# A change to a kernel

A Trainium2 kernel in Tile. Each change is traced through the code before it is run; then its result is given, and at the end why.

## The inputs

From the reference program:

~~~python
D_MODEL = 1024
BATCH = 1
SEQ = 1024
DEPTH = 1
N_META = 16
CHUNK = 64
META_PAD = (-N_META) % CHUNK
GLA_H = 4
GLA_DK = D_MODEL // 2 // GLA_H
GLA_DV = D_MODEL // GLA_H
GLA_LR = 16
GLA_TAU = 16.0
ML_H = 4
ML_DK = D_MODEL // 2 // ML_H
ML_DV = D_MODEL // ML_H
ML_CONV = 4
ML_F_BIAS = 3.0
D_FF = ((8 * D_MODEL // 3) + 127) // 128 * 128
FFN_CONV = 3
EPS = 1e-6
GLA_QK = GLA_H * GLA_DK
GLA_V = GLA_H * GLA_DV
ML_QK = ML_H * ML_DK
ML_V = ML_H * ML_DV
IN_SIZES = (GLA_QK, GLA_QK, GLA_V, GLA_V, GLA_LR,
            ML_QK, ML_QK, ML_V, ML_V, ML_H, ML_H,
            D_MODEL, D_MODEL)
N_IN = sum(IN_SIZES)
kernel_name = 'hybrid_gla_mlstm_convffn_meta'
_drawn_inputs = setup_inputs
def setup_inputs(seed: int = 0) -> dict:
    key = jax.random.key(seed)
    ks = jax.random.split(key, 24)
    nrm = lambda k, shape, s: jax.random.normal(k, shape, jnp.float32) * s
    f_off = sum(IN_SIZES[:10])
    b_in = nrm(ks[4], (DEPTH, N_IN), 0.02)
    b_in = b_in.at[:, f_off:f_off + ML_H].add(ML_F_BIAS)
    return {
        'x': jax.random.normal(ks[0], (BATCH, SEQ, D_MODEL), jnp.float32),
        'meta': nrm(ks[1], (N_META, D_MODEL), 1.0),
        'norm_mix': 1.0 + nrm(ks[2], (DEPTH, D_MODEL), 0.02),
        'w_in': nrm(ks[3], (DEPTH, D_MODEL, N_IN), D_MODEL ** -0.5),
        'b_in': b_in,
        'gla_w_gate': nrm(ks[5], (DEPTH, GLA_LR, GLA_QK), GLA_LR ** -0.5),
        'gla_b_gate': nrm(ks[6], (DEPTH, GLA_QK), 0.02),
        'gla_norm': 1.0 + nrm(ks[7], (DEPTH, GLA_DV), 0.02),
        'ml_conv_w': nrm(ks[8], (DEPTH, ML_CONV, 2 * ML_QK), ML_CONV ** -0.5),
        'ml_conv_b': nrm(ks[9], (DEPTH, 2 * ML_QK), 0.02),
        'ml_norm': 1.0 + nrm(ks[10], (DEPTH, ML_V), 0.02),
        'w_branch_gla': nrm(ks[11], (DEPTH, GLA_V, D_MODEL), GLA_V ** -0.5),
        'w_branch_ml': nrm(ks[12], (DEPTH, ML_V, D_MODEL), ML_V ** -0.5),
        'w_out': nrm(ks[13], (DEPTH, D_MODEL, D_MODEL), D_MODEL ** -0.5),
        'norm_ffn': 1.0 + nrm(ks[14], (DEPTH, D_MODEL), 0.02),
        'ffn_w_up': nrm(ks[15], (DEPTH, D_MODEL, 2 * D_FF), D_MODEL ** -0.5),
        'ffn_conv_w': nrm(ks[16], (DEPTH, FFN_CONV, 2 * D_FF), FFN_CONV ** -0.5),
        'ffn_conv_b': nrm(ks[17], (DEPTH, 2 * D_FF), 0.02),
        'ffn_w_down': nrm(ks[18], (DEPTH, D_FF, D_MODEL), D_FF ** -0.5),
        'norm_final': 1.0 + nrm(ks[19], (D_MODEL,), 0.02),
    }
def setup_inputs(seed=0):
    import zlib
    import numpy as np
    out = dict(_drawn_inputs(seed))
    spreads = {}
    factors = {'norm_mix': 3.16,
     'gla_b_gate': 8.0,
     'gla_norm': 8.0,
     'ml_conv_b': 64.0,
     'ml_norm': 64.0,
     'norm_ffn': 11.501,
     'ffn_conv_b': 11.531,
     'norm_final': 8.065}
    for name, (base, spread) in spreads.items():
        noise = np.random.default_rng([zlib.crc32(name.encode()), seed]).standard_normal(out[name].shape)
        drawn = base * np.exp(spread * noise) if base else spread * noise
        out[name] = __import__('jax').numpy.asarray(drawn.astype(out[name].dtype))
    for name, factor in factors.items():
        out[name] = (out[name] * factor).astype(out[name].dtype)
    return out
~~~

## The kernel

This version passes the check below. Parts that the changes do not touch are left out, as marked.

~~~python
from contextlib import ExitStack
import concourse.bass as bass
import concourse.tile as tile
from concourse import mybir
from concourse._compat import with_exitstack
from concourse.masks import make_identity
F32 = mybir.dt.float32
F32R = mybir.dt.float32r
U8 = mybir.dt.uint8
AF = mybir.ActivationFunctionType
OP = mybir.AluOpType
PSUM = bass.MemoryType.PSUM
DRAM = bass.MemoryType.DRAM
P = 128
D = 1024
NM = 16
SEQ = 1024
T = NM + SEQ
NK = D // P
NP = SEQ + 2
T0 = NM - 2
NC = SEQ // P
H = 4
DV = 256
FF = 2816
NJ = FF // P
EPS = 1e-6
QS = float(P) ** -0.5
BIG = 1e30
O_GQ, O_GK, O_GV, O_GR, O_LR = 0, 512, 1024, 2048, 3072
O_MQ, O_MK, O_MV, O_MO, O_MI, O_MF, O_GA, O_GB = 3088, 3600, 4112, 5136, 6160, 6164, 6168, 7192
TH_ALL = [(0, 348), (348, 346), (694, 346)]
TH_POST = [(0, 342), (342, 342), (684, 342)]
@with_exitstack
def hybrid_kernel(ctx, tc, x, meta, norm_mix, w_in, b_in, gla_w_gate, gla_b_gate, gla_norm,
# ... lines 36 to 41 left out
    def rowb(ap, off, n):
        return bass.AP(tensor=ap.tensor, offset=ap.offset + off, ap=[[0, P], [1, n]])
    def hp(n):
        return tc.high_priority(offset=n)
    const = ctx.enter_context(tc.tile_pool(name="const", bufs=1))
    dram = ctx.enter_context(tc.tile_pool(name="dram", bufs=1, space=DRAM))
    r1 = ctx.enter_context(tc.tile_pool(name="r1", bufs=1))
    wctx = ctx.enter_context(ExitStack())
    wp = wctx.enter_context(tc.tile_pool(name="wp", bufs=3))
    heads_ctx = ctx.enter_context(ExitStack())
    hd = heads_ctx.enter_context(tc.tile_pool(name="hd", bufs=1, side="right"))
    ps_ctx = heads_ctx.enter_context(ExitStack())
    ps = ps_ctx.enter_context(tc.tile_pool(name="ps", bufs=1, space=PSUM))
    ident = const.tile([P, P], F32, name="ident")
    make_identity(nc, ident)
    epsb = const.tile([P, 1], F32, name="epsb")
    nc.vector.memset(epsb, EPS)
    one1 = const.tile([P, 1], F32, name="one1")
    nc.vector.memset(one1, 1.0)
    mhalf = const.tile([P, 1], F32, name="mhalf")
    nc.vector.memset(mhalf, -0.5)
    def rstd_of(ss, n, w, pool, name):
        v = pool.tile([P, w], F32, name=name + "v", tag="rv", bufs=4)
        nc.vector.tensor_scalar(v, ss, 1.0 / n, EPS, OP.mult, OP.add)
        r = pool.tile([P, w], F32, name=name + "r", tag="rr", bufs=4)
        nc.gpsimd.tensor_tensor(r, v, mhalf.to_broadcast([P, w]), OP.pow)
        return r
    def prep(src, shape, name, pad=None, eng=None):
        raw = wp.tile(shape, F32, name="wr_" + name, tag="wr", bufs=2)
        if pad:
            nc.gpsimd.memset(raw, 0.0)
        for sl, ap in src:
            nc.sync.dma_start(sl(raw), ap)
        wH = wp.tile(shape, F32R, name="wH_" + name, tag="wH")
        wL = wp.tile(shape, F32R, name="wL_" + name, tag="wL")
        nc.scalar.activation(wH, raw, AF.Copy)
        (eng or nc.gpsimd).tensor_tensor(wL, raw, wH.bitcast(F32), OP.subtract)
        return wH, wL
    def wsrc(w, k0, nk, n0, n):
        return [(lambda r: r, w[k0 * P:(k0 + nk) * P, n0:n0 + n].rearrange("(k p) n -> p k n", p=P))]
    class Units:
        def __init__(self):
            self.specs, self.got, self.done = [], {}, 0
        def add(self, src, shape, name, pad=None, eng=None):
            self.specs.append((src, shape, name, pad, eng))
            return len(self.specs) - 1
        def get(self, u, ahead=2):
            while self.done <= min(u + ahead, len(self.specs) - 1):
                with hp(PRI_W if self.done > 2 else 1):
                    self.got[self.done] = prep(*self.specs[self.done])
                self.done += 1
            return self.got[u]
    PRI_W, PRI_E = 2500, 2500
    U = Units()
    def proj_cm(u, thirds, base, evac):
        wH, wL = U.get(u, 2 if u > 2 else 0)
        for t0, n in thirds:
            pt = ps.tile([P, 512], F32, name=f"pj{u}_{t0}", tag="pj", bufs=3)
            i = 0
            for k in range(NK):
                for a, b in ((wH, xH), (wH, xL), (wL, xH)):
                    nc.tensor.matmul(pt[:, :n], a[:, k, :], b[:, k, base + t0:base + t0 + n],
                                     start=(i == 0), stop=(i == 3 * NK - 1))
                    i += 1
            with hp(PRI_E):
                evac(pt[:, :n], t0, n)
            yield
    def together(*gens):
        gens = list(gens)
        while gens:
            for g in list(gens):
                try:
                    next(g)
                except StopIteration:
                    gens.remove(g)
                    continue
                yield
    def proj_v(us, bB, vt):
        for u in us:
            U.get(u)
        for c in range(NC + 1):
            t0 = 0 if c == 0 else NM + P * (c - 1)
            n = NM if c == 0 else P
            pt = ps.tile([P, 512], F32, name=f"pv{us[0]}_{c}", tag="pj", bufs=3)
            i = 0
            for k in range(NK):
                wH, wL = U.got[us[k // 4]]
                for a, b in ((xH, wH), (xH, wL), (xL, wH)):
                    nc.tensor.matmul(pt[:, :DV], a[:, k, t0:t0 + P], b[:, k % 4, :],
# ... lines 131 to 135 left out
    def u_cm(w, n0, name):
        return U.add(wsrc(w, 0, NK, n0, P), [P, NK, P], name)
    def u_v(n0, name):
        return [U.add(wsrc(w_in, 4 * g, 4, n0, DV), [P, 4, DV], f"{name}{g}") for g in range(2)]
    uk, uq, uv, ur, uga, ugb = {}, {}, {}, {}, {}, {}
# ... lines 141 to 153 left out
    def gate_units(s):
        h = s % 4
        o = (O_GR if s < 4 else O_MO) + DV * h
        ur[s] = [u_cm(w_in, o + P * j, f"r{s}_{j}") for j in range(2)]
# ... lines 158 to 165 left out
    xH = r1.tile([P, NK, T], F32R, name="xH", tag="RH")
    xL = r1.tile([P, NK, T], F32R, name="xL", tag="RL")
    gmix = hd.tile([P, D], F32, name="gmix", tag="bc")
    xts = []
    for i in range(NC + 1):
        n = NM if i == 0 else P
        tag, bufs = [("w", 5), ("q", 2), ("k", 2)][(i >= 5) + (i >= 7)]
        xt = hd.tile([P, T], F32, name=f"xt{i}", tag=tag, bufs=bufs)
# ... lines 174 to 179 left out
    for i in range(NC + 1):
        n = NM if i == 0 else P
        c0 = 0 if i == 0 else NM + P * (i - 1)
        xt = xts[i]
        ss = hd.tile([P, 1], F32, name=f"xss{i}", tag="ss1", bufs=3)
        junk = hd.tile([P, T], F32, name=f"xj{i}", tag="of", bufs=1)
        nc.scalar.activation(junk[:n, :D], xt[:n, :D], AF.Square, accum_out=ss[:n])
        v = hd.tile([P, 1], F32, name=f"xv{i}", tag="xv", bufs=3)
        nc.vector.tensor_scalar(v[:n], ss[:n], 1.0 / D, EPS, OP.mult, OP.add)
        rs = hd.tile([P, 1], F32, name=f"xr{i}", tag="xr", bufs=3)
        nc.gpsimd.tensor_tensor(rs[:n], v[:n], mhalf[:n], OP.pow)
        nc.vector.scalar_tensor_tensor(xt[:n, :D], xt[:n, :D], rs[:n], gmix[:n], OP.mult, OP.mult)
        for g in range(2):
            tp = ps.tile([P, 4, P], F32, name=f"xtp{i}_{g}", tag="s", bufs=3)
# ... lines 194 to 196 left out
            h4 = xH[:, 4 * g:4 * g + 4, c0:c0 + n]
            nc.scalar.activation(h4, tp[:, :, :n], AF.Copy)
            nc.vector.tensor_tensor(xL[:, 4 * g:4 * g + 4, c0:c0 + n], tp[:, :, :n], h4.bitcast(F32), OP.subtract)
    va = hd.tile([P, T], F32, name="va", tag="w", bufs=5)[:, :P]
# ... lines 201 to 208 left out
    C_GQ, C_GK, C_GR, C_MQ, C_MK, C_MO, C_GA, C_GB, C_GN, C_CW, C_CB, C_MN, C_NF = at
    col = const.tile([P, row], F32, name="col")
    tp = ps.tile([P, 512], F32, name="coltp", tag="s", bufs=3)
# ... lines 212 to 214 left out
    vf = hd.tile([P, T], F32, name="vf", tag="w", bufs=5)[:88, :2 * P].rearrange("p (a b) -> p a b", b=P)
# ... lines 216 to 218 left out
    fc = const.tile([P, 4, 44], F32, name="fc")
    for i in range(2):
        tp = ps.tile([P, 512], F32, name=f"ftp{i}", tag="s", bufs=3)
        nc.tensor.transpose(tp[:, :88], vf[:, i, :], ident[:88, :88])
        nc.vector.tensor_copy(fc[:, 2 * i:2 * i + 2, :].rearrange("p a b -> p (a b)"), tp[:, :88])
    def cc(i):
        return col[:, i:i + 1]
    bsm = const.tile([P, 1], F32, name="bsm")
    nc.vector.memset(bsm, 0.0)
    nc.vector.memset(bsm[0:32], 1.0)
    for p0, off, n in ((0, O_LR, 16), (32, O_MI, 4), (64, O_MF, 4)):
        nc.scalar.dma_start(bsm[p0:p0 + n], bass.AP(tensor=b_in.tensor, offset=b_in.offset + off, ap=[[1, n], [1, 1]]))
    wg = hd.tile([NM + 1, 512], F32, name="wg")
    nc.scalar.dma_start(wg[0:16, :], gla_w_gate[0])
    nc.scalar.dma_start(wg[16:17, :], gla_b_gate)
    rmask = hd.tile([P, T], F32, name="rmask")
    nc.gpsimd.memset(rmask, 1.0)
    nc.gpsimd.memset(rmask[:, 0:1], 0.0)
    nc.gpsimd.memset(rmask[:, NM:].rearrange("p (n w) -> p n w", w=P)[:, :, 0:1], 0.0)
    lmask = {}
    for b in (32, 16, 8, 4, 2, 1):
        mf = hd.tile([P, T], F32, name=f"mf{b}", tag="w", bufs=5)[:, :P]
# ... lines 241 to 248 left out
        mu = hd.tile([P, P], U8, name=f"mu{b}")
        nc.vector.tensor_copy(mu, mf)
        lmask[b] = mu
    mu = hd.tile([P, P], U8, name="mu0")
    nc.vector.tensor_copy(mu, ident)
    lmask[0] = mu
    big = hd.tile([P, P], F32, name="big")
# ... lines 256 to 258 left out
    osc = {(g, p): dram.tile([NK, P, NP], F32, name=f"osc{g}{p}") for g in "gm" for p in "HL"}
    gsc = {g: dram.tile([NK, P, NP], F32, name=f"gsc{g}") for g in "ab"}
    rsc = dram.tile([2, H, T], F32, name="rsc")
    heads = {}
    def head_proj(s):
        h = s % 4
        hh = heads[s] = {}
        bB = hd.tile([P, DV], F32, name=f"bB{s}", tag="bB", bufs=2)
        nc.sync.dma_start(bB, rowb(b_in, (O_GV if s < 4 else O_MV) + DV * h, DV))
        kT = hd.tile([P, T + 3], F32, name=f"kT{s}", tag="k", bufs=2)
        qT = hd.tile([P, T + 3], F32, name=f"qT{s}", tag="q", bufs=2)
        hh["k"], hh["q"] = kT, qT
        if s < 4:
            pk = proj_cm(uk[s], TH_ALL, 0, lambda p, t0, n: nc.scalar.activation(
                kT[:, t0:t0 + n], p, AF.Identity, bias=cc(C_GK + h)))
            pq = proj_cm(uq[s], TH_POST, T0, lambda p, t0, n: nc.scalar.activation(
                qT[:, t0:t0 + n], p, AF.Identity, bias=cc(C_GQ + h), scale=QS))
            if s == 0:
                yield from together(pk, pq, proj_cm(uk["lr"], TH_ALL, 0, lambda p, t0, n: nc.scalar.activation(
                    raw_s[0:96, t0:t0 + n], p[0:96, :], AF.Identity, bias=bsm[0:96])))
            else:
                yield from pk
# ... lines 281 to 286 left out
        vt = hd.tile([P, NC + 1, DV + 1], F32, name=f"v{s}", tag="v", bufs=2)
# ... lines 288 to 291 left out
    def gate_proj(s):
        hh = heads[s]
        hh["r"] = []
        for j in range(2):
            r = hd.tile([P, NP], F32, name=f"r{s}_{j}", tag="r", bufs=2)
            c = (C_GR if s < 4 else C_MO) + 2 * (s % 4) + j
            hh["r"].append(r)
            yield from proj_cm(ur[s][j], TH_POST, T0, lambda p, t0, n, r=r, c=c: nc.scalar.activation(
                r[:, t0:t0 + n], p, AF.Identity, bias=cc(c)))
    def merge_gate(which, j):
        u = (uga if which == "a" else ugb)[j]
        c = (C_GA if which == "a" else C_GB) + j
        st = wp.tile([P, T], F32, name=f"g{which}{j}", tag="gst", bufs=1)
        yield from proj_cm(u, TH_POST, T0, lambda p, t0, n: nc.scalar.activation(
            st[:, t0:t0 + n], p, AF.Identity, bias=cc(c)))
        nc.sync.dma_start(gsc[which][j], st[:, :NP])
    raw_s = hd.tile([P, T], F32, name="raw_s", tag="raw", bufs=1)
    tcol = hd.tile([P, NC + 1, 4, 4], F32, name="tcol")
    def wtile(name):
        return hd.tile([P, T], F32, name=name, tag="w", bufs=5)
    def chunks(t):
        return t.rearrange("p (n w) -> p n w", w=P)
    def small_rows():
        li, f = raw_s[32:36], raw_s[64:68]
        w1, w2, st = wtile("sr1"), wtile("sr2"), wtile("srst")
# ... lines 317 to 319 left out
        nc.scalar.activation(e, e, AF.Exp, scale=-1.0)
# ... lines 321 to 328 left out
        F = w2[r32]
# ... lines 330 to 334 left out
        M = w2[0:4]
# ... lines 336 to 357 left out
        for g in range(3):
            tp = ps.tile([P, 4, P], F32, name=f"rtp{g}", tag="s", bufs=3)
# ... lines 360 to 371 left out
    def post(s, o, om, sc, ncols, last):
# ... lines 373 to 384 left out
        for j in range(2):
            r = hh["r"][j]
            of = hd.tile([P, T], F32, name=f"of{s}_{j}", tag="of", bufs=1)
            for gi in range(2):
                tp = ps.tile([P, 4, P], F32, name=f"ot{s}_{j}_{gi}", tag="s", bufs=3)
# ... lines 390 to 396 left out
            tp = ps.tile([P, 4, P], F32, name=f"otm{s}_{j}", tag="s", bufs=3)
            nc.tensor.transpose(tp[:, 0, :2], om[:, j * P:(j + 1) * P], ident[:2, :2])
            nc.vector.scalar_tensor_tensor(of[:, 0:2], tp[:, 0, :2], ncols[j], r[:, 0:2], OP.mult, OP.mult)
            oH = hd.tile([P, NP], F32R, name=f"oH{s}_{j}", tag="oH", bufs=1)
# ... lines 401 to 405 left out
    A = hd.tile([P, NC, P], F32, name="A", tag="A", bufs=1)
    nc.gpsimd.memset(A, 0.0)
    def state(name):
        return hd.tile([P, DV + 1], F32, name=name, tag="S", bufs=4)
    def gla(s):
        h = s
        hh = heads[s]
        kT, qT, vt = hh["k"], hh["q"], hh["v"]
        kv, qv = kT[:, NM:T], qT[:, 2:NP]
        def lv(t, b):
            return t.rearrange("p (n h w) -> p n h w", h=2, w=b)
        def scores(lt, rt, b):
            for g in range(2):
                pt = ps.tile([P, 4, P], F32, name=f"sc{s}_{b}_{g}", tag="s", bufs=3)
                for i in range(4):
                    c = 4 * g + i
                    nc.tensor.matmul(pt[:, i, :], lt[:, P * c:P * (c + 1)], rt[:, P * c:P * (c + 1)], start=True, stop=True)
                if b == 64:
                    nc.scalar.activation(A[0:64, 4 * g:4 * g + 4, 64:128], pt[0:64, :, 64:128], AF.Copy)
                else:
                    nc.vector.copy_predicated(A[:, 4 * g:4 * g + 4, :], lmask[b][:, None, :].to_broadcast([P, 4, P]), pt)
        scores(kv, qv, 0)
        yield
        la = wtile(f"la{s}")
        pre = []
        for t0, n in TH_ALL:
            pt = ps.tile([P, 512], F32, name=f"pre{s}_{t0}", tag="s", bufs=3)
            nc.tensor.matmul(pt[:, :n], wg[:, P * h:P * (h + 1)], raw_s[0:NM + 1, t0:t0 + n], start=True, stop=True)
            pre.append((pt, la[:, t0:t0 + n], n))
        for pt, l, n in pre:
            nc.scalar.activation(l, pt[:, :n], AF.Abs)
        nc.scalar.activation(la, la, AF.Exp, scale=-1.0)
        nc.scalar.activation(la, la, AF.Ln, bias=one1)
        for pt, l, n in pre:
            nc.vector.scalar_tensor_tensor(l, pt[:, :n], 0.0, l, OP.min, OP.subtract)
        bc = hd.tile([P, T], F32, name=f"bc{s}", tag="bc")
# ... lines 442 to 444 left out
        def level(b):
            pk = wtile(f"pk{s}_{b}")
            pv = lv(pk[:, :SEQ], b)
            n = SEQ // (2 * b)
            if b == 1:
                nc.scalar.activation(pv[:, :, 1, :], lv(la[:, NM:], 1)[:, :, 1, :], AF.Exp, scale=1.0 / 16)
                nc.gpsimd.tensor_copy(pv[:, :, 0, :], lv(kv, 1)[:, :, 0, :])
            else:
                b4 = lv(bcv, b)
                ref = b4[:, :, 0, b - 1:b].to_broadcast([P, n, b])
                nc.vector.tensor_tensor(pv[:, :, 0, :], ref, b4[:, :, 0, :], OP.subtract)
                nc.vector.tensor_tensor(pv[:, :, 1, :], b4[:, :, 1, :], ref, OP.subtract)
                nc.scalar.activation(pk[:, :SEQ], pk[:, :SEQ], AF.Exp, scale=1.0 / 16)
                nc.gpsimd.tensor_tensor(pv[:, :, 0, :], pv[:, :, 0, :], lv(kv, b)[:, :, 0, :], OP.mult)
            nc.vector.tensor_tensor(pv[:, :, 1, :], pv[:, :, 1, :], lv(qv, b)[:, :, 1, :], OP.mult)
            return pk
        pk = level(1)
        yield
        yield
        for b in (2, 4, 8, 16, 32, 64):
            nk = level(b)
            scores(pk, pk, b // 2)
            pk = nk
            yield
        kh = wtile(f"kh{s}")
# ... lines 470 to 472 left out
        nc.scalar.activation(kh, kh, AF.Exp, scale=1.0 / 16)
        nc.vector.tensor_tensor(kh, kh, kT[:, :T], OP.mult)
        k14 = hd.tile([P, NM], F32, name=f"k14{s}", tag="k14", bufs=2)
# ... lines 476 to 479 left out
        dl = hd.tile([P, NC], F32, name=f"dl{s}", tag="dl", bufs=2)
        nc.scalar.activation(dl, bl.rearrange("p n w -> p (n w)"), AF.Exp, scale=1.0 / 16)
        scores(pk, pk, 64)
# ... lines 483 to 486 left out
        q2 = hd.tile([P, 2, 2], F32, name=f"q2{s}", tag="q2", bufs=2)
        nc.vector.memset(q2, 0.0)
        nc.vector.tensor_copy(q2[:, 0, 0:1], qT[:, 0:1])
        nc.vector.tensor_copy(q2[:, 1, 1:2], qT[:, 1:2])
        KT = hd.tile([P, T], F32, name=f"KT{s}", tag="of", bufs=1)
        K0 = hd.tile([NM, 2, P], F32, name=f"K0{s}", tag="K0", bufs=1)
        tp = ps.tile([P, 4, P], F32, name=f"k0t{s}", tag="s", bufs=3)
        nc.tensor.transpose(tp[:NM, 0, :], k14, ident)
        nc.tensor.transpose(tp[:NM, 1, :], kh[:, :NM], ident)
        nc.scalar.activation(K0, tp[:NM, 0:2, :], AF.Copy)
        for g in range(2):
            tp = ps.tile([P, 4, P], F32, name=f"kt{s}_{g}", tag="s", bufs=3)
# ... lines 499 to 503 left out
        def upd(c2):
            up = ps.tile([P, 2, DV], F32, name=f"up{s}_{c2}", tag="s", bufs=3)
            for i in range(2):
                c = 2 * c2 + i
                if c < NC - 1:
                    nc.tensor.matmul(up[:, i, :], KT[:, P * c:P * (c + 1)], vt[:, c + 1, :DV], start=True, stop=True)
            return up
        up = ps.tile([P, 2, DV], F32, name=f"u0{s}", tag="s", bufs=3)
        for i in range(2):
            nc.tensor.matmul(up[:, i, :], K0[:, i, :], vt[:NM, 0, :DV], start=True, stop=True)
        S14, S = state("S14"), state("S")
        nc.scalar.activation(S14[:, :DV], up[:, 0, :], AF.Copy)
        nc.scalar.activation(S[:, :DV], up[:, 1, :], AF.Copy)
        up = upd(0)
        om = hd.tile([2, DV + 1], F32, name=f"om{s}", tag="om", bufs=1)
        ss = hd.tile([P, NC + 1], F32, name=f"ss{s}", tag="ss", bufs=2)
        junk = hd.tile([P, DV], F32, name=f"junk{s}", tag="junk", bufs=1)
        nc.vector.memset(ss, 1.0)
        yield
        op = ps.tile([P, 2, DV], F32, name=f"omp{s}", tag="ot", bufs=2)
        nc.tensor.matmul(op[:2, 0, :], q2[:, 0, :], S14[:, :DV], start=True, stop=False)
        nc.tensor.matmul(op[:2, 0, :], q2[:, 1, :], S[:, :DV], start=False, stop=True)
# ... lines 526 to 528 left out
        def o(c):
            return oraw[c // 4][:, DV * (c % 4):DV * (c % 4 + 1)]
        for c2 in range(NC // 2):
            op = ps.tile([P, 2, DV], F32, name=f"op{s}_{c2}", tag="ot", bufs=2)
            nup = upd(c2 + 1) if c2 < NC // 2 - 1 else None
            st = []
            for i in range(2):
                c = 2 * c2 + i
                st.append(S)
                if c < NC - 1:
                    Sn = state(f"S{s}_{c}")
                    nc.vector.scalar_tensor_tensor(Sn[:, :DV], S[:, :DV], dl[:, c:c + 1], up[:, i, :], OP.mult, OP.add)
                    S = Sn
# ... lines 542 to 552 left out
        sc = rstd_of(ss, DV, NC + 1, hd, f"rs{s}")
        yield from post(s, o, om[:, :DV], sc, [cc(C_GN + j) for j in range(2)], last)
    def mlstm(s):
        h = s - 4
        hh = heads[s]
        vt = hh["v"]
        W1 = DV + 1
        MB = hd.tile([P, T], F32, name=f"MB{s}", tag="raw", bufs=1)
        nc.sync.dma_start(MB[:, :SEQ], rowb(rsc, h * T + NM, SEQ))
        WB = wtile(f"WB{s}")
        nc.sync.dma_start(WB[:, :SEQ], rowb(rsc, (H + h) * T + NM, SEQ))
        def conv(z, i, tag, name):
            y = hd.tile([P, T], F32, name=name, tag=tag, bufs=1)
            nc.scalar.activation(y, z[:, 3:3 + T], AF.Identity, bias=cc(C_CB + i), scale=cc(C_CW + 24 + i))
            for j in range(3):
                nc.vector.scalar_tensor_tensor(y, z[:, j:j + T], cc(C_CW + 8 * j + i), y, OP.mult, OP.add)
            return y
        kc = conv(hh["k"], 4 + h, "A", f"kc{s}")
        yield
        qc = conv(hh["q"], h, "bc", f"qc{s}")
# ... lines 573 to 575 left out
        kv, qv = kc[:, NM:], qc[:, NM:]
# ... lines 577 to 581 left out
        gp = hd.tile([P, NC], F32, name=f"gp{s}", tag="dl", bufs=2)
        nc.vector.tensor_copy(gp, chunks(WB[:, :SEQ])[:, :, P - 1])
        yield
        KT = hd.tile([P, T], F32, name=f"KT{s}", tag="of", bufs=1)
        K0 = hd.tile([NM, 2, P], F32, name=f"K0{s}", tag="K0", bufs=1)
        tp = ps.tile([P, 4, P], F32, name=f"k0t{s}", tag="s", bufs=3)
        nc.tensor.transpose(tp[:NM, 0, :], kc[:, :NM], ident)
        nc.vector.tensor_scalar(K0[:, 0, :], tp[:NM, 0, :], tcol[:NM, 0, 3, h:h + 1], None, OP.mult)
        nc.vector.tensor_scalar(K0[:, 1, :], tp[:NM, 0, :], tcol[:NM, 0, 1, h:h + 1], None, OP.mult)
        for g in range(2):
            tp = ps.tile([P, 4, P], F32, name=f"kt{s}_{g}", tag="s", bufs=3)
# ... lines 593 to 598 left out
        for g in range(2):
            pt = ps.tile([P, 4, P], F32, name=f"msc{s}_{g}", tag="s", bufs=3)
# ... lines 601 to 605 left out
        q2 = hd.tile([P, 2, 2], F32, name=f"q2{s}", tag="q2", bufs=2)
        nc.vector.memset(q2, 0.0)
        for i in range(2):
            nc.vector.tensor_scalar(q2[:, i, i:i + 1], qc[:, T0 + i:T0 + i + 1], QS, None, OP.mult)
# ... lines 610 to 612 left out
        def upd(c):
            if c >= NC - 1:
                return None
            up = ps.tile([P, 512], F32, name=f"up{s}_{c}", tag="s", bufs=3)
            nc.tensor.matmul(up[:, :W1], KT[:, P * c:P * (c + 1)], vt[:, c + 1, :], start=True, stop=True)
            return up
        st = []
        for i in range(2):
            up = ps.tile([P, 512], F32, name=f"u0{s}{i}", tag="s", bufs=3)
            nc.tensor.matmul(up[:, :W1], K0[:, i, :], vt[:NM, 0, :], start=True, stop=True)
            C = state(f"C{s}i{i}")
            nc.scalar.activation(C, up[:, :W1], AF.Copy)
            st.append(C)
        om = hd.tile([2, W1], F32, name=f"om{s}", tag="om", bufs=1)
        ss = hd.tile([P, NC + 1], F32, name=f"ss{s}", tag="ss", bufs=2)
        dn = hd.tile([P, NC + 1], F32, name=f"dn{s}", tag="dn", bufs=2)
        junk = hd.tile([P, DV], F32, name=f"junk{s}", tag="junk", bufs=1)
        nc.vector.memset(ss, 1.0)
        nc.vector.memset(dn, 1.0)
        up = upd(0)
        yield
        op = ps.tile([P, 512], F32, name=f"omp{s}", tag="ot", bufs=2)
        nc.tensor.matmul(op[:2, :W1], q2[:, 0, :], st[0], start=True, stop=False)
        nc.tensor.matmul(op[:2, :W1], q2[:, 1, :], st[1], start=False, stop=True)
# ... lines 637 to 639 left out
        C = st[1]
        oraw = [wtile(f"or{s}_{i}") for i in range(2)]
        def o(c):
            return oraw[c // 4][:, DV * (c % 4):DV * (c % 4 + 1)]
        for c in range(NC):
            op = ps.tile([P, 512], F32, name=f"op{s}_{c}", tag="ot", bufs=2)
            nup = upd(c + 1)
            Cp = C
            if up is not None:
                C = state(f"C{s}_{c}")
# ... lines 650 to 660 left out
        rc = hd.tile([P, NC + 1], F32, name=f"rc{s}", tag="rc", bufs=2)
# ... lines 662 to 664 left out
        sc = rstd_of(ss, DV, NC + 1, hd, f"rs{s}")
# ... lines 666 to 668 left out
    def advance():
        while side:
            try:
                next(side[0])
                return
            except StopIteration:
                side.pop(0)
    def main(gen):
        for _ in gen:
            advance()
# ... lines 679 to 693 left out
    r2 = mix_ctx.enter_context(tc.tile_pool(name="r2", bufs=1, side="right", reuse_waits="tile"))
    ps2 = ctx.enter_context(tc.tile_pool(name="ps2", bufs=1, space=PSUM, reuse_waits="tile"))
    def load_o(g, pool, tags, n):
        t = {}
        for p in "HL":
            t[p] = pool.tile([P, NK, n], F32R, name=f"o{g}{p}", tag=f"{tags}{p}")
        for k in range(NK):
            for p in "HL":
                nc.sync.dma_start(t[p][:, k, :NP].bitcast(F32), osc[g, p][k])
        return t["H"], t["L"]
# ... lines 704 to 706 left out
    def prod3(u, X, kouter, name):
        wH, wL = U.get(u)
        pt = ps2.tile([P, 3, 512], F32, name=name, tag="big", bufs=2)
        XH, XL = X
        order = [(k, i) for k in range(NK) for i in range(3)] if kouter else [(k, i) for i in range(3) for k in range(NK)]
        for k, i in order:
            t0, n = TH_POST[i]
            for a, b, j in ((wH, XH, 0), (wH, XL, 1), (wL, XH, 2)):
                nc.tensor.matmul(pt[:, i, :n], a[:, k, :], b[:, k, t0:t0 + n],
                                 start=(k == 0 and j == 0), stop=(k == NK - 1 and j == 2))
        return pt[:, :, :342]
    def th(t):
        return t[:, :NP].rearrange("p (a b) -> p a b", a=3)
    yg = [r2.tile([P, NP], F32, name=f"yg{j}", tag=f"Y{j}") for j in range(NK)]
# ... lines 721 to 727 left out
        pt = prod3(ubg[j], og, j < 2, f"bg{j}")
# ... lines 729 to 731 left out
    yH = r2.tile([P, NK, NP], F32R, name="yH", tag="OH")
    yL = r2.tile([P, NK, NP], F32R, name="yL", tag="OL")
    for j in range(NK):
        if j % 2:
            sb = r2.tile([P, NP], F32, name=f"sb{j}", tag="hn", bufs=1)
        else:
            sb = wp.tile([P, T], F32, name=f"sb{j}", tag="gst", bufs=1)[:, :NP]
        nc.sync.dma_start(sb, gsc["b"][j])
        nc.scalar.activation(sb, sb, AF.Sigmoid)
        pt = prod3(ubm[j], om_, j < 1, f"bm{j}")
# ... lines 742 to 749 left out
    for t in range(NC + 1):
        a = r2.tile([P, NP], F32, name=f"h{t}", tag=f"Y{t - 1}") if t else wp.tile([P, T], F32, name="h0", tag="gst", bufs=1)
# ... lines 752 to 756 left out
    hH = r1.tile([P, NK, T], F32R, name="hH", tag="RH")
    hL = r1.tile([P, NK, T], F32R, name="hL", tag="RL")
    hsc = dram.tile([NC, P, D], F32, name="hsc")
    hss = const.tile([P, NC + 1, 4], F32, name="hss")
    nc.vector.memset(hss, 0.0)
    def norm2a(t):
# ... lines 763 to 765 left out
        ss = const.tile([P, 1], F32, name=f"hs{t}", tag="hs", bufs=2)
        nc.vector.tensor_reduce(ss, hss[:, t, :], mybir.AxisListType.X, OP.add)
        v = const.tile([P, 1], F32, name=f"hv{t}", tag="hv", bufs=2)
        nc.vector.tensor_scalar(v, ss, 1.0 / D, EPS, OP.mult, OP.add)
        rs = const.tile([P, 1], F32, name=f"hr{t}", tag="hr", bufs=2)
        nc.gpsimd.tensor_tensor(rs, v, mhalf, OP.pow)
        hn = r2.tile([P, NP], F32, name=f"hn{t}", tag="hn", bufs=1)[:, :D]
        nc.vector.tensor_scalar(hn[:n], hacc[t][:n, :D], rs[:n], None, OP.mult)
        return hn
    def norm2b(t, hn):
        n = 2 if t == 0 else P
        c0 = 0 if t == 0 else 2 + P * (t - 1)
        for g in range(2):
            tp = ps2.tile([P, 4, P], F32, name=f"htp{t}_{g}", tag="sm", bufs=2)
# ... lines 780 to 788 left out
    hn = None
    for n in range(4):
        for u in uo[n]:
            U.get(u)
        for t in range(NC + 1):
            t0 = 0 if t == 0 else 2 + P * (t - 1)
            m = 2 if t == 0 else P
            pt = ps2.tile([P, 3, 512], F32, name=f"po{n}_{t}", tag="big", bufs=2)
            i = 0
            for k in range(NK):
                wH, wL = U.got[uo[n][k // 4]]
                for a, b in ((yH, wH), (yH, wL), (yL, wH)):
                    nc.tensor.matmul(pt[:, 0, :DV], a[:, k, t0:t0 + P], b[:, k % 4, :],
                                     start=(i == 0), stop=(i == 3 * NK - 1))
                    i += 1
            with hp(PRI_E):
                h = hacc[t][:m, DV * n:DV * (n + 1)]
                nc.vector.tensor_tensor(h, pt[:m, 0, :DV], h, OP.add)
                junk = const.tile([P, DV], F32, name=f"hj{n}_{t}", tag="hj", bufs=1)
# ... lines 808 to 814 left out
    ff = ctx.enter_context(tc.tile_pool(name="ff", bufs=1, side="right", reuse_waits="tile"))
    acc = []
    for t in range(NC):
        a = ff.tile([P, D], F32, name=f"acc{t}")
        nc.sync.dma_start(a, hsc[t])
        acc.append(a)
    GS = 2
    groups = [list(range(g, min(g + GS, NJ))) for g in range(0, NJ, GS)]
    uup, udn = {}, {}
    def add_up(gi):
        for j in groups[gi]:
            uup[j] = (u_cm(w_up, P * j, f"ug{j}"), u_cm(w_up, FF + P * j, f"uu{j}"))
    def add_dn(gi):
        g = groups[gi]
        udn[gi] = [U.add(wsrc(w_dn, g[0], 2, 512 * n, 512), [P, 2, 512], f"dn{gi}_{n}") for n in range(2)]
# ... lines 830 to 835 left out
    def up(j):
        cv = []
        for i, u in enumerate(uup[j]):
            jj = j + NJ * i
            pt = prod3(u, (hH, hL), False, f"up{u}")
            y = ff.tile([P, NP + 2], F32, name=f"cv{u}", tag=f"cv{i}", bufs=2)
# ... lines 842 to 852 left out
        a = ff.tile([P, SEQ], F32R, name=f"aH{j}", tag="aH", bufs=GS + 2)
        b = ff.tile([P, SEQ], F32R, name=f"aL{j}", tag="aL", bufs=GS + 2)
# ... lines 855 to 857 left out
    gfin = ff.tile([P, D], F32, name="gfin")
    nc.sync.dma_start(gfin, rowb(norm_final, 0, D))
    def down(gi, last):
        g = groups[gi]
        def products(pt, n, t):
            wH, wL = U.got[udn[gi][n]]
            i = 0
            for kk, j in enumerate(g):
                aH, aL = act[j]
                for a, b in ((aH, wH), (aH, wL), (aL, wH)):
                    nc.tensor.matmul(pt, a[:, P * t:P * (t + 1)], b[:, kk, :],
                                     start=(i == 0), stop=(i == 3 * len(g) - 1))
                    i += 1
        def piece(n, t):
            pt = ps2.tile([P, 512], F32, name=f"pd{gi}_{n}_{t}", tag="sm", bufs=2)
            products(pt, n, t)
            with hp(PRI_E):
                nc.vector.tensor_tensor(acc[t][:, 512 * n:512 * (n + 1)], pt, acc[t][:, 512 * n:512 * (n + 1)], OP.add)
# ... lines 876 to 883 left out
        for t in range(NC):
            pt = ps2.tile([P, 3, 512], F32, name=f"pl{t}", tag="big", bufs=2)
            for n in range(2):
                products(pt[:, n, :], n, t)
            ss = const.tile([P, 2], F32, name=f"fss{t}", tag="fs", bufs=2)
            fo = ff.tile([P, NP + 2], F32, name=f"fo{t}", tag=f"cv{t % 2}", bufs=2)[:, :D]
# ... lines 890 to 895 left out
            v = const.tile([P, 1], F32, name=f"fv{t}", tag="hv", bufs=2)
# ... lines 897 to 899 left out
            rs = const.tile([P, 1], F32, name=f"fr{t}", tag="hr", bufs=2)
# ... lines 901 to 911 left out
_INS = ["x", "meta", "norm_mix", "w_in", "b_in", "gla_w_gate", "gla_b_gate", "gla_norm", "ml_conv_w",
        "ml_conv_b", "ml_norm", "w_branch_gla", "w_branch_ml", "w_out", "norm_ffn", "ffn_w_up",
        "ffn_conv_w", "ffn_conv_b", "ffn_w_down", "norm_final"]
_OUTS = [((1, SEQ, D), "float32")]
def kernel(**inputs):
# ... lines 917 to 923 left out
    for name in _INS:
        a = _np.ascontiguousarray(inputs[name])
        arrays[f"in_{name}_dram"] = a
        args.append(nc.dram_tensor(f"in_{name}_dram", a.shape, _mybir.dt.from_np(a.dtype), kind="ExternalInput").ap())
    for i, (shape, dtype) in enumerate(_OUTS):
        dt = _mybir.dt.from_np(_np.dtype(dtype))
        args.append(nc.dram_tensor(f"out_{i}_dram", shape, dt, kind="ExternalOutput").ap())
# ... lines 931 to 935 left out
~~~

## The check

Each version is built for the chip and then run in the instruction-level simulator with its race detector on. The run must end, and the outputs must be finite and agree with the reference within bounds. A version can fail by a data race, a semaphore race, a deadlock, NaN or inf, wrong values, a read of memory that it has not written, or a refusal by the build. The simulator fills memory that was never written with NaN and refuses most reads of bytes that still belong to an earlier tile. Tile gives a tile its slot at its first write; tiles of one tag take their slots in the order in which the code first writes them, while other ready work may be reordered; a deadlock over slots is found when the kernel is built.

## Change 1, to the kernel above

~~~diff
--- before.py
+++ after.py
@@ -31,6 +31,8 @@
 O_MQ, O_MK, O_MV, O_MO, O_MI, O_MF, O_GA, O_GB = 3088, 3600, 4112, 5136, 6160, 6164, 6168, 7192
 TH_ALL = [(0, 348), (348, 346), (694, 346)]
 TH_POST = [(0, 342), (342, 342), (684, 342)]
+SEG_ALL = [(0, 272), (272, 256), (528, 256), (784, 256)]
+SEG_POST = [(0, 258), (258, 256), (514, 256), (770, 256)]
 @with_exitstack
 def hybrid_kernel(ctx, tc, x, meta, norm_mix, w_in, b_in, gla_w_gate, gla_b_gate, gla_norm,
                   ml_conv_w, ml_conv_b, ml_norm, w_branch_gla, w_branch_ml, w_out, norm_ffn,
@@ -60,6 +62,8 @@
     nc.vector.memset(one1, 1.0)
     mhalf = const.tile([P, 1], F32, name="mhalf")
     nc.vector.memset(mhalf, -0.5)
+    warm = const.tile([P, 1], F32, name="warm")
+    nc.scalar.activation(warm, one1, AF.Exp)
     def rstd_of(ss, n, w, pool, name):
         v = pool.tile([P, w], F32, name=name + "v", tag="rv", bufs=4)
         nc.vector.tensor_scalar(v, ss, 1.0 / n, EPS, OP.mult, OP.add)
@@ -124,6 +128,19 @@
             n = NM if c == 0 else P
             pt = ps.tile([P, 512], F32, name=f"pv{us[0]}_{c}", tag="pj", bufs=3)
             i = 0
+            if c == 0:
+                for k in range(NK):
+                    for b in U.got[us[k // 4]]:
+                        nc.tensor.matmul(pt[:, :DV], xM[:, 48 * k:48 * k + P], b[:, k % 4, :],
+                                         start=(i == 0), stop=(i == 2 * NK - 1))
+                        i += 1
+                with hp(PRI_E):
+                    lo = hd.tile([NM, DV], F32, name=f"vlo{us[0]}", tag="junk", bufs=1)
+                    nc.scalar.activation(lo, pt[32:48, :DV], AF.Copy)
+                    nc.vector.tensor_tensor(lo, pt[:NM, :DV], lo, OP.add)
+                    nc.vector.tensor_tensor(vt[:NM, 0, :DV], lo, bB[:NM, :], OP.add)
+                yield
+                continue
             for k in range(NK):
                 wH, wL = U.got[us[k // 4]]
                 for a, b in ((xH, wH), (xH, wL), (xL, wH)):
@@ -165,6 +182,8 @@
         ugb[j] = u_cm(w_in, O_GB + P * j, f"gb{j}")
     xH = r1.tile([P, NK, T], F32R, name="xH", tag="RH")
     xL = r1.tile([P, NK, T], F32R, name="xL", tag="RL")
+    xM = hd.tile([P, NK * 48 + 80], F32R, name="xM")
+    nc.gpsimd.memset(xM.bitcast(F32), 0.0)
     gmix = hd.tile([P, D], F32, name="gmix", tag="bc")
     xts = []
     for i in range(NC + 1):
@@ -196,7 +215,12 @@
                 nc.tensor.transpose(tp[:, j, :n], xt[:n, k * P:(k + 1) * P], ident[:n, :n])
             h4 = xH[:, 4 * g:4 * g + 4, c0:c0 + n]
             nc.scalar.activation(h4, tp[:, :, :n], AF.Copy)
-            nc.vector.tensor_tensor(xL[:, 4 * g:4 * g + 4, c0:c0 + n], tp[:, :, :n], h4.bitcast(F32), OP.subtract)
+            l4 = xL[:, 4 * g:4 * g + 4, c0:c0 + n]
+            nc.vector.tensor_tensor(l4, tp[:, :, :n], h4.bitcast(F32), OP.subtract)
+            if i == 0:
+                m4 = xM[:, 192 * g:192 * (g + 1)].rearrange("p (k w) -> p k w", w=48)
+                nc.scalar.activation(m4[:, :, 0:NM], h4.bitcast(F32), AF.Copy)
+                nc.scalar.activation(m4[:, :, 32:48], l4.bitcast(F32), AF.Copy)
     va = hd.tile([P, T], F32, name="va", tag="w", bufs=5)[:, :P]
     segs = [(b_in, O_GQ, 4), (b_in, O_GK, 4), (b_in, O_GR, 8), (b_in, O_MQ, 4), (b_in, O_MK, 4),
             (b_in, O_MO, 8), (b_in, O_GA, 8), (b_in, O_GB, 8), (gla_norm, 0, 2), (ml_conv_w, 0, 32),
@@ -236,7 +260,7 @@
     nc.gpsimd.memset(rmask[:, 0:1], 0.0)
     nc.gpsimd.memset(rmask[:, NM:].rearrange("p (n w) -> p n w", w=P)[:, :, 0:1], 0.0)
     lmask = {}
-    for b in (32, 16, 8, 4, 2, 1):
+    for b in (16, 8, 4, 2, 1):
         mf = hd.tile([P, T], F32, name=f"mf{b}", tag="w", bufs=5)[:, :P]
         nc.gpsimd.memset(mf, 0.0)
         half = mf.rearrange("p (n h w) -> p n h w", h=2, w=b)[:, :, 1, :]
@@ -269,12 +293,12 @@
         qT = hd.tile([P, T + 3], F32, name=f"qT{s}", tag="q", bufs=2)
         hh["k"], hh["q"] = kT, qT
         if s < 4:
-            pk = proj_cm(uk[s], TH_ALL, 0, lambda p, t0, n: nc.scalar.activation(
+            pk = proj_cm(uk[s], TH_ALL if s else SEG_ALL, 0, lambda p, t0, n: nc.scalar.activation(
                 kT[:, t0:t0 + n], p, AF.Identity, bias=cc(C_GK + h)))
-            pq = proj_cm(uq[s], TH_POST, T0, lambda p, t0, n: nc.scalar.activation(
+            pq = proj_cm(uq[s], TH_POST if s else SEG_POST, T0, lambda p, t0, n: nc.scalar.activation(
                 qT[:, t0:t0 + n], p, AF.Identity, bias=cc(C_GQ + h), scale=QS))
             if s == 0:
-                yield from together(pk, pq, proj_cm(uk["lr"], TH_ALL, 0, lambda p, t0, n: nc.scalar.activation(
+                yield from together(pk, pq, proj_cm(uk["lr"], SEG_ALL, 0, lambda p, t0, n: nc.scalar.activation(
                     raw_s[0:96, t0:t0 + n], p[0:96, :], AF.Identity, bias=bsm[0:96])))
             else:
                 yield from pk
@@ -420,10 +444,18 @@
                 for i in range(4):
                     c = 4 * g + i
                     nc.tensor.matmul(pt[:, i, :], lt[:, P * c:P * (c + 1)], rt[:, P * c:P * (c + 1)], start=True, stop=True)
-                if b == 64:
-                    nc.scalar.activation(A[0:64, 4 * g:4 * g + 4, 64:128], pt[0:64, :, 64:128], AF.Copy)
-                else:
-                    nc.vector.copy_predicated(A[:, 4 * g:4 * g + 4, :], lmask[b][:, None, :].to_broadcast([P, 4, P]), pt)
+                nc.vector.copy_predicated(A[:, 4 * g:4 * g + 4, :], lmask[b][:, None, :].to_broadcast([P, 4, P]), pt)
+        def scores_pair(pk, b):
+            m = 64 // b
+            pt = ps.tile([P, 4, P], F32, name=f"sc{s}_{b}", tag="s", bufs=3)
+            for i in range(4):
+                nc.tensor.matmul(pt[:, i, :], pk[:, P * i:P * (i + 1)], pk[:, 512 + P * i:512 + P * (i + 1)], start=True, stop=True)
+            A2 = A.rearrange("p (i c) t -> p i c t", c=2)
+            for c in range(2):
+                for n in range(m):
+                    p0 = b * (m * c + n)
+                    nc.scalar.activation(A2[2 * b * n:2 * b * n + b, :, c, 2 * b * n + b:2 * b * (n + 1)],
+                                         pt[p0:p0 + b, :, p0:p0 + b], AF.Copy)
         scores(kv, qv, 0)
         yield
         la = wtile(f"la{s}")
@@ -444,26 +476,33 @@
         yield
         def level(b):
             pk = wtile(f"pk{s}_{b}")
-            pv = lv(pk[:, :SEQ], b)
             n = SEQ // (2 * b)
+            if b < 32:
+                pv = lv(pk[:, :SEQ], b)
+                pe, pl = pv[:, :, 0, :], pv[:, :, 1, :]
+            else:
+                pe, pl = (pk[:, 512 * i:512 * (i + 1)].rearrange("p (n w) -> p n w", w=b) for i in range(2))
             if b == 1:
-                nc.scalar.activation(pv[:, :, 1, :], lv(la[:, NM:], 1)[:, :, 1, :], AF.Exp, scale=1.0 / 16)
-                nc.gpsimd.tensor_copy(pv[:, :, 0, :], lv(kv, 1)[:, :, 0, :])
+                nc.scalar.activation(pl, lv(la[:, NM:], 1)[:, :, 1, :], AF.Exp, scale=1.0 / 16)
+                nc.gpsimd.tensor_copy(pe, lv(kv, 1)[:, :, 0, :])
             else:
                 b4 = lv(bcv, b)
                 ref = b4[:, :, 0, b - 1:b].to_broadcast([P, n, b])
-                nc.vector.tensor_tensor(pv[:, :, 0, :], ref, b4[:, :, 0, :], OP.subtract)
-                nc.vector.tensor_tensor(pv[:, :, 1, :], b4[:, :, 1, :], ref, OP.subtract)
+                nc.vector.tensor_tensor(pe, ref, b4[:, :, 0, :], OP.subtract)
+                nc.vector.tensor_tensor(pl, b4[:, :, 1, :], ref, OP.subtract)
                 nc.scalar.activation(pk[:, :SEQ], pk[:, :SEQ], AF.Exp, scale=1.0 / 16)
-                nc.gpsimd.tensor_tensor(pv[:, :, 0, :], pv[:, :, 0, :], lv(kv, b)[:, :, 0, :], OP.mult)
-            nc.vector.tensor_tensor(pv[:, :, 1, :], pv[:, :, 1, :], lv(qv, b)[:, :, 1, :], OP.mult)
+                nc.gpsimd.tensor_tensor(pe, pe, lv(kv, b)[:, :, 0, :], OP.mult)
+            nc.vector.tensor_tensor(pl, pl, lv(qv, b)[:, :, 1, :], OP.mult)
             return pk
         pk = level(1)
         yield
         yield
         for b in (2, 4, 8, 16, 32, 64):
             nk = level(b)
-            scores(pk, pk, b // 2)
+            if b == 64:
+                scores_pair(pk, 32)
+            else:
+                scores(pk, pk, b // 2)
             pk = nk
             yield
         kh = wtile(f"kh{s}")
@@ -479,21 +518,20 @@
         nc.vector.tensor_tensor(k14[:, :NM - 1], k14[:, :NM - 1], kT[:, :NM - 1], OP.mult)
         dl = hd.tile([P, NC], F32, name=f"dl{s}", tag="dl", bufs=2)
         nc.scalar.activation(dl, bl.rearrange("p n w -> p (n w)"), AF.Exp, scale=1.0 / 16)
-        scores(pk, pk, 64)
+        scores_pair(pk, 64)
         yield
         qh = wtile(f"qh{s}")
         nc.scalar.activation(qh[:, :SEQ], bcv, AF.Exp, scale=1.0 / 16)
         nc.vector.tensor_tensor(qh[:, :SEQ], qh[:, :SEQ], qv, OP.mult)
-        q2 = hd.tile([P, 2, 2], F32, name=f"q2{s}", tag="q2", bufs=2)
-        nc.vector.memset(q2, 0.0)
-        nc.vector.tensor_copy(q2[:, 0, 0:1], qT[:, 0:1])
-        nc.vector.tensor_copy(q2[:, 1, 1:2], qT[:, 1:2])
         KT = hd.tile([P, T], F32, name=f"KT{s}", tag="of", bufs=1)
-        K0 = hd.tile([NM, 2, P], F32, name=f"K0{s}", tag="K0", bufs=1)
+        K0 = hd.tile([NM, P], F32, name=f"K0{s}", tag="K0", bufs=1)
+        A0 = hd.tile([NM, 2], F32, name=f"A0{s}", tag="A0", bufs=1)
         tp = ps.tile([P, 4, P], F32, name=f"k0t{s}", tag="s", bufs=3)
-        nc.tensor.transpose(tp[:NM, 0, :], k14, ident)
-        nc.tensor.transpose(tp[:NM, 1, :], kh[:, :NM], ident)
-        nc.scalar.activation(K0, tp[:NM, 0:2, :], AF.Copy)
+        nc.tensor.transpose(tp[:NM, 0, :], kh[:, :NM], ident)
+        nc.tensor.matmul(tp[:NM, 1, 0:1], k14, qT[:, 0:1], start=True, stop=True)
+        nc.tensor.matmul(tp[:NM, 1, 1:2], kh[:, :NM], qT[:, 1:2], start=True, stop=True)
+        nc.scalar.activation(K0, tp[:NM, 0, :], AF.Copy)
+        nc.scalar.activation(A0, tp[:NM, 1, 0:2], AF.Copy)
         for g in range(2):
             tp = ps.tile([P, 4, P], F32, name=f"kt{s}_{g}", tag="s", bufs=3)
             for i in range(4):
@@ -509,11 +547,9 @@
                     nc.tensor.matmul(up[:, i, :], KT[:, P * c:P * (c + 1)], vt[:, c + 1, :DV], start=True, stop=True)
             return up
         up = ps.tile([P, 2, DV], F32, name=f"u0{s}", tag="s", bufs=3)
-        for i in range(2):
-            nc.tensor.matmul(up[:, i, :], K0[:, i, :], vt[:NM, 0, :DV], start=True, stop=True)
-        S14, S = state("S14"), state("S")
-        nc.scalar.activation(S14[:, :DV], up[:, 0, :], AF.Copy)
-        nc.scalar.activation(S[:, :DV], up[:, 1, :], AF.Copy)
+        nc.tensor.matmul(up[:, 0, :], K0, vt[:NM, 0, :DV], start=True, stop=True)
+        S = state(f"S{s}")
+        nc.scalar.activation(S[:, :DV], up[:, 0, :], AF.Copy)
         up = upd(0)
         om = hd.tile([2, DV + 1], F32, name=f"om{s}", tag="om", bufs=1)
         ss = hd.tile([P, NC + 1], F32, name=f"ss{s}", tag="ss", bufs=2)
@@ -521,8 +557,7 @@
         nc.vector.memset(ss, 1.0)
         yield
         op = ps.tile([P, 2, DV], F32, name=f"omp{s}", tag="ot", bufs=2)
-        nc.tensor.matmul(op[:2, 0, :], q2[:, 0, :], S14[:, :DV], start=True, stop=False)
-        nc.tensor.matmul(op[:2, 0, :], q2[:, 1, :], S[:, :DV], start=False, stop=True)
+        nc.tensor.matmul(op[:2, 0, :], A0, vt[:NM, 0, :DV], start=True, stop=True)
         nc.vector.tensor_copy(om[:, :DV], op[:2, 0, :])
         nc.scalar.activation(junk[:2, :DV], om[:, :DV], AF.Square, accum_out=ss[:2, 0:1])
         oraw = [wtile(f"or{s}_{i}") for i in range(2)]
@@ -583,11 +618,14 @@
         nc.vector.tensor_copy(gp, chunks(WB[:, :SEQ])[:, :, P - 1])
         yield
         KT = hd.tile([P, T], F32, name=f"KT{s}", tag="of", bufs=1)
-        K0 = hd.tile([NM, 2, P], F32, name=f"K0{s}", tag="K0", bufs=1)
+        K0 = hd.tile([NM, P], F32, name=f"K0{s}", tag="K0", bufs=1)
+        A0 = hd.tile([NM, 2], F32, name=f"A0{s}", tag="A0", bufs=1)
         tp = ps.tile([P, 4, P], F32, name=f"k0t{s}", tag="s", bufs=3)
         nc.tensor.transpose(tp[:NM, 0, :], kc[:, :NM], ident)
-        nc.vector.tensor_scalar(K0[:, 0, :], tp[:NM, 0, :], tcol[:NM, 0, 3, h:h + 1], None, OP.mult)
-        nc.vector.tensor_scalar(K0[:, 1, :], tp[:NM, 0, :], tcol[:NM, 0, 1, h:h + 1], None, OP.mult)
+        nc.tensor.matmul(tp[:NM, 1, 0:2], kc[:, :NM], qc[:, T0:NM], start=True, stop=True)
+        nc.vector.tensor_scalar(K0, tp[:NM, 0, :], tcol[:NM, 0, 1, h:h + 1], None, OP.mult)
+        nc.vector.tensor_scalar(A0[:, 0:1], tp[:NM, 1, 0:1], QS, tcol[:NM, 0, 3, h:h + 1], OP.mult, OP.mult)
+        nc.vector.tensor_scalar(A0[:, 1:2], tp[:NM, 1, 1:2], QS, tcol[:NM, 0, 1, h:h + 1], OP.mult, OP.mult)
         for g in range(2):
             tp = ps.tile([P, 4, P], F32, name=f"kt{s}_{g}", tag="s", bufs=3)
             for i in range(4):
@@ -603,10 +641,6 @@
                 nc.tensor.matmul(pt[:, i, :], kv[:, P * c:P * (c + 1)], qv[:, P * c:P * (c + 1)], start=True, stop=True)
             w = wt[:, 512 * g:512 * (g + 1)]
             nc.vector.scalar_tensor_tensor(w, pt.rearrange("p a b -> p (a b)"), QS, w, OP.mult, OP.mult)
-        q2 = hd.tile([P, 2, 2], F32, name=f"q2{s}", tag="q2", bufs=2)
-        nc.vector.memset(q2, 0.0)
-        for i in range(2):
-            nc.vector.tensor_scalar(q2[:, i, i:i + 1], qc[:, T0 + i:T0 + i + 1], QS, None, OP.mult)
         nc.vector.scalar_tensor_tensor(WB[:, :SEQ], qv, QS, WB[:, :SEQ], OP.mult, OP.mult)
         qh = WB
         yield
@@ -616,13 +650,10 @@
             up = ps.tile([P, 512], F32, name=f"up{s}_{c}", tag="s", bufs=3)
             nc.tensor.matmul(up[:, :W1], KT[:, P * c:P * (c + 1)], vt[:, c + 1, :], start=True, stop=True)
             return up
-        st = []
-        for i in range(2):
-            up = ps.tile([P, 512], F32, name=f"u0{s}{i}", tag="s", bufs=3)
-            nc.tensor.matmul(up[:, :W1], K0[:, i, :], vt[:NM, 0, :], start=True, stop=True)
-            C = state(f"C{s}i{i}")
-            nc.scalar.activation(C, up[:, :W1], AF.Copy)
-            st.append(C)
+        up = ps.tile([P, 512], F32, name=f"u0{s}", tag="s", bufs=3)
+        nc.tensor.matmul(up[:, :W1], K0, vt[:NM, 0, :], start=True, stop=True)
+        C = state(f"C{s}")
+        nc.scalar.activation(C, up[:, :W1], AF.Copy)
         om = hd.tile([2, W1], F32, name=f"om{s}", tag="om", bufs=1)
         ss = hd.tile([P, NC + 1], F32, name=f"ss{s}", tag="ss", bufs=2)
         dn = hd.tile([P, NC + 1], F32, name=f"dn{s}", tag="dn", bufs=2)
@@ -632,12 +663,10 @@
         up = upd(0)
         yield
         op = ps.tile([P, 512], F32, name=f"omp{s}", tag="ot", bufs=2)
-        nc.tensor.matmul(op[:2, :W1], q2[:, 0, :], st[0], start=True, stop=False)
-        nc.tensor.matmul(op[:2, :W1], q2[:, 1, :], st[1], start=False, stop=True)
+        nc.tensor.matmul(op[:2, :W1], A0, vt[:NM, 0, :], start=True, stop=True)
         nc.vector.tensor_copy(om, op[:2, :W1])
         nc.scalar.activation(junk[:2, :DV], om[:, :DV], AF.Square, accum_out=ss[:2, 0:1])
         nc.vector.tensor_copy(dn[:2, 0:1], om[:, DV:W1])
-        C = st[1]
         oraw = [wtile(f"or{s}_{i}") for i in range(2)]
         def o(c):
             return oraw[c // 4][:, DV * (c % 4):DV * (c % 4 + 1)]
@@ -786,24 +815,34 @@
                 nc.scalar.activation(h, tp[:, j, :n], AF.Copy, scale=cc(C_NF + k))
                 nc.vector.scalar_tensor_tensor(hL[:, k, c0:c0 + n], tp[:, j, :n], cc(C_NF + k), h.bitcast(F32),
                                                OP.mult, OP.subtract)
+    yM = r2.tile([P, NK * 34 + 94], F32R, name="yM")
+    nc.gpsimd.memset(yM.bitcast(F32), 0.0)
+    m3 = yM[:, :NK * 34].rearrange("p (k w) -> p k w", w=34)
+    nc.scalar.activation(m3[:, :, 0:2], yH[:, :, 0:2].bitcast(F32), AF.Copy)
+    nc.scalar.activation(m3[:, :, 32:34], yL[:, :, 0:2].bitcast(F32), AF.Copy)
     hn = None
     for n in range(4):
         for u in uo[n]:
             U.get(u)
         for t in range(NC + 1):
-            t0 = 0 if t == 0 else 2 + P * (t - 1)
+            t0 = 2 + P * (t - 1)
             m = 2 if t == 0 else P
             pt = ps2.tile([P, 3, 512], F32, name=f"po{n}_{t}", tag="big", bufs=2)
             i = 0
             for k in range(NK):
                 wH, wL = U.got[uo[n][k // 4]]
-                for a, b in ((yH, wH), (yH, wL), (yL, wH)):
-                    nc.tensor.matmul(pt[:, 0, :DV], a[:, k, t0:t0 + P], b[:, k % 4, :],
-                                     start=(i == 0), stop=(i == 3 * NK - 1))
+                yk = yM[:, 34 * k:34 * k + P]
+                for a, b in ((yH[:, k, t0:t0 + P], wH), (yH[:, k, t0:t0 + P], wL), (yL[:, k, t0:t0 + P], wH)) if t else ((yk, wH), (yk, wL)):
+                    nc.tensor.matmul(pt[:, 0, :DV], a, b[:, k % 4, :],
+                                     start=(i == 0), stop=(i == (3 if t else 2) * NK - 1))
                     i += 1
             with hp(PRI_E):
                 h = hacc[t][:m, DV * n:DV * (n + 1)]
                 nc.vector.tensor_tensor(h, pt[:m, 0, :DV], h, OP.add)
+                if t == 0:
+                    lo = const.tile([2, DV], F32, name=f"hlo{n}", tag="hlo", bufs=1)
+                    nc.scalar.activation(lo, pt[32:34, 0, :DV], AF.Copy)
+                    nc.vector.tensor_tensor(h, h, lo, OP.add)
                 junk = const.tile([P, DV], F32, name=f"hj{n}_{t}", tag="hj", bufs=1)
                 nc.scalar.activation(junk[:m], h, AF.Square, accum_out=hss[:m, t, n:n + 1])
             if n == 3:
~~~

### Trace

**Step 1. Inventory, in diff order.**
- `SEG_ALL`, `SEG_POST`: column splits used for head 0 only.
- `warm`: a const [128,1] tile and one Exp.
- `proj_v`, c == 0: two matmuls per k from `xM`; new tile `lo`, tag "junk", bufs 1; reads `pt[32:48]`.
- `xM` [128,464] F32R in `hd`: memset, then filled for i == 0.
- Masks: b = 32 dropped.
- `scores` loses its b == 64 branch; `scores_pair` is added; `level` packs early and late halves for b ≥ 32.
- `gla` and `mlstm`: `K0` shrinks to [16,128], `A0` [16,2] is new, `q2` and the first of two states go.
- Output projection: `yM` [128,366] F32R in `r2`, `hlo` [2,256] in const, new t == 0 operands.

**Step 2. Segments.** 272 + 3·256 = 1040 = T. 258 + 3·256 = 1026 = NP. With base 14 the last post column is 14 + 770 + 256 = 1040. The widest piece, 272, fits the 512-column `pt`. `together` holds one pj tile each for k, q and lr. The k evacuation may wait for a "k" slot held by xt7 or xt8, but those are released through "s" tiles, not "pj" tiles, so no cycle forms.

**Step 3. xM: bounds and contents.** The width is 8·48 + 80 = 464, and window k = 7 is 336..463, the last column exactly. For g = 1, `xM[:, 192:384]` is blocks 4..7. Window k puts xH on output partitions 0..15, zeros on 16..31 and xL on 32..47; partitions 48 and up get the next block and are never read. The memset writes all gaps and the tail first. Over `wH, wL`, rows 0..15 sum to xH(wH+wL) and rows 32..47 to xL(wH+wL). Their sum contains the former three products plus the small xL·wL. `start` holds at i = 0 and `stop` at i = 15 = 2·8−1. The real values are written with F32R output, and zero is exact under the F32 view.

**Step 4. The read at partition 32.** `nc.scalar.activation(lo, pt[32:48, :DV], AF.Copy)` takes 16 partitions at quadrant start 32 and writes at 0. ScalarE may read PSUM. The next VectorE add has one PSUM input; the last add reads `lo` and `bB`, both SBUF at partition 0. Tile orders the two engines on this bank.

**Step 5. Does `lo` in tag "junk", bufs 1, deadlock?** `proj_v` of a later head can advance at a yield inside `gla(s)`, between two uses of `junk(s)`. Then `lo` waits for `junk(s)` to be released, and its pj tile waits with it. The remaining `junk(s)` uses need `vt(s)`, "S", "ot", "s" and "w" slots. None of these is fed by pj tiles issued after `lo(s+1)`, which produce later heads' k, q, v or gate tiles. The gate tile r(s) is used by `post`, after the printed junk work. Conversely, if `lo(s+1)` is written before `junk(s)`, it needs weights, `bB(s+1)` and `vt(s+1)`; the latter needs head s−1 finished, which is earlier work. No printed cycle exists. Part of `gla`, `mlstm` and the driver is left out.

**Step 6. Packed levels.** b = 32: n = 1024/64 = 16, and 16·32 = 512 columns per half. b = 64: n = 8, again 512. Both halves are written before Exp reads all 1024. The shapes of `pe`, `pl`, `ref` and `lv(kv, b)[:, :, 0, :]` are [128,n,b]. For b < 32 the old view is kept. In the loop, b = 2..32 calls `scores` with masks 1, 2, 4, 8, 16; b = 64 calls `scores_pair(pk, 32)`; 64 follows. Mask 32 has no printed reader left.

**Step 7. `scores_pair` by hand.**
- b = 32: i = 0 covers packed groups 0..3, that is chunks 0 and 1, two pairs each. c = 0, n = 0: pt[0:32, :, 0:32] to A[0:32, ., 32:64]. c = 0, n = 1: p0 = 32 to A2[64:96, ., 0, 96:128]. c = 1, n = 1: p0 = 96 to A2[64:96, ., 1, 96:128]. i = 3 gives chunks 6 and 7.
- b = 64: c = 1: p0 = 64 to A2[0:64, ., 1, 64:128].

All cross blocks are wholly causal, so no mask is needed. Operand starts 0, 32, 64, 96 with 32 partitions, or 0 and 64 with 64, stay inside the array. The step for i is two chunks along one partition.

**Step 8. A0 in `gla`.** Formerly row 0 was q14·(Σ k14_j v_j) and row 1 q15·(Σ kh_j v_j). Now `A0[j,0]` = k14_j·qT[:,0], `A0[j,1]` = kh_j·qT[:,1], and `A0`ᵀ·`vt[:NM, 0]` is the same sum reordered. qT column 0 is token 14 by base T0. The three writes into `tp` each complete their group, so clearing written bits disturbs no open sum. Both copies read exactly the written bytes. `K0` now carries the kh state, as the old index 1 did.

**Step 9. A0 in `mlstm`.** `tp[:NM, 1, 0:2]` is k·q for tokens 14 and 15. Column 0 gets QS·tcol index 3, column 1 QS·tcol index 1, matching the old `K0` and `q2` factors. `C` is now defined before `Cp = C` and equals old `st[1]`. `st` has no printed reader afterwards. `vt[:NM, 0, :]` supplies 257 columns, as before.

**Step 10. Output projection.** Width is 272 + 94 = 366; window k = 7 ends at 238 + 128 = 366. Rows 0..1 hold yH, rows 32..33 yL. For t = 0, t0 = −126, but the slices with it stand in the branch taken only for t ≠ 0. `stop` is at 15 for t = 0 and 23 otherwise. `h` receives both halves before the Square; `hlo` is written before its add. For t = 8, 898 + 128 = 1026.

**Step 11. Space.** Phase 2 adds 1464 (`yM`) + 1024 (`hlo`) + a few bytes. Known sizes: r1 66560, wp 36928, const about 3232, Y tags 32832, OH and OL 65664, hn 4104: 209320. With the additions this is about 211840, plus some 216 of padding, near 212060 against about 208 KiB. In phase 1, `xM` adds 1856 while `K0` gives back 512 and mask 32 gives back 128, with `hlo` in const too; growth is about 2.3 KB. Lines in `post` and `small_rows` are left out, so that total cannot be closed. What is printed fits, narrowly.

**Step 12. Warm.** `one1` is memset before Exp reads it; `warm` has no reader.

**Step 13. Weighing.** No printed index, mask or sum breaks. The riskiest new access is `lo` in the single "junk" slot; it is closed because later junk uses need nothing that follows `lo` in "pj". The residual risk is SBUF room. The forecast is a run that ends with matching values.

Verdict before the run: it passes the check (chance of passing: 77 in 100).

### Result

The version was refused by the build.

~~~text
ValueError: Not enough space for pool "hd" with 102.875 kb per partition, max_allocated=0 in MemoryType.SB. There was 102.59375 kb per partition left
  Pool allocated at kernel.py:54
  line 971, in kernel: hybrid_kernel(tc, *args)
~~~

## Trying a fix

The pool "hd" asks for 102.875 kb per partition, and 102.59375 kb is left: 288 bytes short. Step 11 left this total open and judged that it fits. Within "hd", xM adds 1856 bytes and A0 a padded 32, while K0 gives back 512, the dropped mask 128 and q2 a padded 64: a growth of 1184. The room left also shrinks, because const stands beside "hd" from the start: warm takes a padded 32 and the new tag "hlo" 1024, although that tile is used only in the output projection, after the heads. A repair must free 288 bytes. Of these, `hlo` is the idle 1024: its last reader comes before junk `hj` is first written in the same iteration, so both can share the slot "hj", as `vlo` shares "junk".

~~~diff
--- before.py
+++ after.py
@@ -841,5 +841,5 @@
                 nc.vector.tensor_tensor(h, pt[:m, 0, :DV], h, OP.add)
                 if t == 0:
-                    lo = const.tile([2, DV], F32, name=f"hlo{n}", tag="hlo", bufs=1)
+                    lo = const.tile([2, DV], F32, name=f"hlo{n}", tag="hj", bufs=1)
                     nc.scalar.activation(lo, pt[32:34, 0, :DV], AF.Copy)
                     nc.vector.tensor_tensor(h, h, lo, OP.add)
~~~

Const shrinks by 1024 bytes, so 103.59375 kb should be left against 102.875: a margin of 736 bytes. The later pools gain the same room. The shared slot brings waits but no cycle: `hlo` waits for the Square of the previous column block, and `hj` at t = 0 waits for the add that reads `lo`, which needs neither. The main risk is a fault in the rest of change 1 that the refused build hid. Chance of passing: 83 in 100.

The patched version passed the check.

The pass confirms the shortage as the fault: the pool is placed and the rest of change 1 passes the check. The patched version was not run on a chip. The patch cures the fault and keeps every part of the change. `hlo` and the Square's `hj` now take turns in one slot. The printed code shows no other place that must be mended.

## Why change 1 failed

The rule is the allocator's: a pool must fit whole in what the pools beside it leave, and a tag in `const` holds its bytes for the whole kernel, whichever phase writes it. A [2, DV] tile costs as much per partition as a [128, DV] one. Before the change, spare room of 1952 bytes protected these lines; the change takes 2240.

On a chip. The build refuses this version, so no program exists and nothing reaches a chip.

The trace in hindsight. Step 11 went wrong. It estimated the growth about right, 2.3 KB against 2240 bytes, and gave a sum for phase 2, but for phase 1 it wrote that the "total cannot be closed" and still that "What is printed fits, narrowly".

The printed `hd` tiles, each slot rounded up to 32 bytes, add to 105344 bytes, exactly the 102.875 kb asked for. With `r1` 66560, `wp` 36928 and `const` about 4288 (`hlo`, `warm` and an inferred 106-column `col` included), the sum is 213120, which exceeds the step's own limit of about 208 KiB.

Step 13 then named the "junk" slot as the riskiest access and left space as a residual. Step 5, which found no cycle over that slot, holds: the patched version keeps that slot and passes.

To carry over. When a change adds a slot to a pool or enlarges one, add its full free-dimension bytes for each buffer, rounded up and whatever the partition count, to the total of every phase in which the pool is open, including phases that end before the tile is first written. A tile that carries the tag of a slot the pool already holds, and fits in it, adds nothing.
